# S5 scan in the mixer phase: demodulation combine moved to the Pool engine, with double-buffered `dem`/`v_y` and a reordered Vector, Pool and Tensor schedule

A Trainium2 kernel in raw Bass, reviewed for correctness before it was run.

## The reference

~~~python
import math
import jax, jax.numpy as jnp
from jax import lax
import numpy as np
D_MODEL = 2048
BATCH = 1
SEQ = 256
DEPTH = 1
MIX_WIDTH = D_MODEL
SSM_WIDTH = MIX_WIDTH // 2
ATTN_WIDTH = MIX_WIDTH - SSM_WIDTH
SSM_GROUP = 16
SSM_GROUPS = SSM_WIDTH // SSM_GROUP
SSM_STATE = 64
HEAD_DIM = 64
N_HEADS = ATTN_WIDTH // HEAD_DIM
Q_BLOCK = 128
D_FF = ((8 * D_MODEL // 3 + 255) // 256) * 256
N_MOD = 6
EPS = 1e-6
DT_MIN = 1e-3
DT_MAX = 1e-1
IN_COLS = SSM_WIDTH + 3 * ATTN_WIDTH
kernel_name = "hybrid_s5_stickbreaking_adaln_block"
def rmsnorm(x, gain):
    xf = x.astype(jnp.float32)
    xf = xf * lax.rsqrt(jnp.mean(xf * xf, axis=-1, keepdims=True) + EPS)
    return (xf * gain.astype(jnp.float32)).astype(x.dtype)
def s5_mixer(u, a_re, a_im, log_dt, b_re, b_im, c_re, c_im, d_skip, w_glu):
    bsz, seqlen, _ = u.shape
    f32 = jnp.float32
    uf = u.astype(f32).reshape(bsz, seqlen, SSM_GROUPS, SSM_GROUP)
    lam = lax.complex(a_re.astype(f32), a_im.astype(f32))
    dt = jnp.exp(log_dt.astype(f32))[:, None]
    lam_bar = jnp.exp(lam * dt)
    b = lax.complex(b_re.astype(f32), b_im.astype(f32))
    b_bar = ((lam_bar - 1.0) / lam)[..., None] * b
    bu = jnp.einsum('blgh,gph->blgp', uf.astype(jnp.complex64), b_bar)
    a = jnp.broadcast_to(lam_bar, bu.shape)
    def combine(left, right):
        a_l, b_l = left
        a_r, b_r = right
        return a_r * a_l, a_r * b_l + b_r
    _, states = lax.associative_scan(combine, (a, bu), axis=1)
    c = lax.complex(c_re.astype(f32), c_im.astype(f32))
    y = jnp.einsum('ghp,blgp->blgh', c, states).real + d_skip.astype(f32) * uf
    y = jax.nn.gelu(y.reshape(bsz, seqlen, SSM_WIDTH))
    y = y * jax.nn.sigmoid(y @ w_glu.astype(f32))
    return y.astype(u.dtype)
def stick_breaking_attention(q, k, v):
    bsz, seqlen, nh, dh = q.shape
    nblk = seqlen // Q_BLOCK
    f32 = jnp.float32
    qf = q.astype(f32) * (1.0 / math.sqrt(dh))
    kf = k.astype(f32)
    vf = v.astype(f32)
    qb = qf.reshape(bsz, nblk, Q_BLOCK, nh, dh).transpose(1, 0, 3, 2, 4)
    key_pos = jnp.arange(seqlen)
    def one_block(args):
        q_blk, blk_idx = args
        q_pos = blk_idx * Q_BLOCK + jnp.arange(Q_BLOCK)
        z = jnp.einsum('bhqd,bkhd->bhqk', q_blk, kf)
        past = key_pos[None, :] < q_pos[:, None]
        log_keep = jnp.where(past, jax.nn.log_sigmoid(-z), 0.0)
        after = lax.cumsum(log_keep, axis=3, reverse=True) - log_keep
        log_w = jax.nn.log_sigmoid(z) + after
        w = jnp.where(past, jnp.exp(log_w), 0.0)
        return jnp.einsum('bhqk,bkhd->bhqd', w, vf)
    out = lax.map(one_block, (qb, jnp.arange(nblk)))
    out = out.transpose(1, 0, 3, 2, 4).reshape(bsz, seqlen, nh * dh)
    return out.astype(q.dtype)
def setup_inputs(seed: int = 0) -> dict:
    key = jax.random.key(seed)
    ks = jax.random.split(key, 24)
    f32 = jnp.float32
    nrm = lambda k, shape, s: (jax.random.normal(k, shape, f32) * s)
    x = jax.random.normal(ks[0], (BATCH, SEQ, D_MODEL), f32)
    c = jax.random.normal(ks[1], (BATCH, D_MODEL), f32)
    w_ada = nrm(ks[2], (DEPTH, D_MODEL, N_MOD * D_MODEL), D_MODEL ** -0.5)
    b_ada = nrm(ks[3], (DEPTH, N_MOD * D_MODEL), 0.01)
    g_mix = 1.0 + nrm(ks[4], (DEPTH, D_MODEL), 0.02)
    w_in = nrm(ks[5], (DEPTH, D_MODEL, IN_COLS), D_MODEL ** -0.5)
    a_re = -0.5 + nrm(ks[6], (DEPTH, SSM_GROUPS, SSM_STATE), 0.01)
    a_im = (math.pi * jnp.arange(SSM_STATE, dtype=f32))[None, None, :] + nrm(ks[7], (DEPTH, SSM_GROUPS, SSM_STATE), 0.01)
    log_dt = jax.random.uniform(ks[8], (DEPTH, SSM_GROUPS), f32, math.log(DT_MIN), math.log(DT_MAX))
    b_re = nrm(ks[9], (DEPTH, SSM_GROUPS, SSM_STATE, SSM_GROUP), (2 * SSM_GROUP) ** -0.5)
    b_im = nrm(ks[10], (DEPTH, SSM_GROUPS, SSM_STATE, SSM_GROUP), (2 * SSM_GROUP) ** -0.5)
    c_re = nrm(ks[11], (DEPTH, SSM_GROUPS, SSM_GROUP, SSM_STATE), SSM_STATE ** -0.5)
    c_im = nrm(ks[12], (DEPTH, SSM_GROUPS, SSM_GROUP, SSM_STATE), SSM_STATE ** -0.5)
    d_skip = nrm(ks[13], (DEPTH, SSM_GROUPS, SSM_GROUP), 1.0)
    w_glu = nrm(ks[14], (DEPTH, SSM_WIDTH, SSM_WIDTH), SSM_WIDTH ** -0.5)
    q_gain = 1.0 + nrm(ks[15], (DEPTH, HEAD_DIM), 0.02)
    k_gain = 1.0 + nrm(ks[16], (DEPTH, HEAD_DIM), 0.02)
    g_ssm_out = 1.0 + nrm(ks[17], (DEPTH, SSM_WIDTH), 0.02)
    g_attn_out = 1.0 + nrm(ks[18], (DEPTH, ATTN_WIDTH), 0.02)
    w_out = nrm(ks[19], (DEPTH, MIX_WIDTH, D_MODEL), MIX_WIDTH ** -0.5)
    g_ffn = 1.0 + nrm(ks[20], (DEPTH, D_MODEL), 0.02)
    w_gate = nrm(ks[21], (DEPTH, D_MODEL, D_FF), D_MODEL ** -0.5)
    w_up = nrm(ks[22], (DEPTH, D_MODEL, D_FF), D_MODEL ** -0.5)
    w_down = nrm(ks[23], (DEPTH, D_FF, D_MODEL), D_FF ** -0.5)
    return {"x": x, "c": c, "w_ada": w_ada, "b_ada": b_ada, "g_mix": g_mix, "w_in": w_in,
            "a_re": a_re, "a_im": a_im, "log_dt": log_dt, "b_re": b_re, "b_im": b_im,
            "c_re": c_re, "c_im": c_im, "d_skip": d_skip, "w_glu": w_glu,
            "q_gain": q_gain, "k_gain": k_gain, "g_ssm_out": g_ssm_out, "g_attn_out": g_attn_out,
            "w_out": w_out, "g_ffn": g_ffn, "w_gate": w_gate, "w_up": w_up, "w_down": w_down}
def reference(x, c, w_ada, b_ada, g_mix, w_in, a_re, a_im, log_dt, b_re, b_im, c_re, c_im,
              d_skip, w_glu, q_gain, k_gain, g_ssm_out, g_attn_out, w_out, g_ffn, w_gate,
              w_up, w_down):
    bsz, seqlen, _ = x.shape
    h = x
    cond = jax.nn.silu(c.astype(jnp.float32))
    for layer in range(DEPTH):
        mod = (cond @ w_ada[layer].astype(jnp.float32) + b_ada[layer].astype(jnp.float32)).astype(x.dtype)
        shift_m, scale_m, gate_m, shift_f, scale_f, gate_f = jnp.split(mod[:, None, :], N_MOD, axis=-1)
        xm = rmsnorm(h, g_mix[layer]) * (1.0 + scale_m) + shift_m
        proj = xm @ w_in[layer]
        u, q, k, v = jnp.split(proj, [SSM_WIDTH, SSM_WIDTH + ATTN_WIDTH, SSM_WIDTH + 2 * ATTN_WIDTH], axis=-1)
        y_ssm = s5_mixer(u, a_re[layer], a_im[layer], log_dt[layer], b_re[layer], b_im[layer],
                         c_re[layer], c_im[layer], d_skip[layer], w_glu[layer])
        q = rmsnorm(q.reshape(bsz, seqlen, N_HEADS, HEAD_DIM), q_gain[layer])
        k = rmsnorm(k.reshape(bsz, seqlen, N_HEADS, HEAD_DIM), k_gain[layer])
        v = v.reshape(bsz, seqlen, N_HEADS, HEAD_DIM)
        y_attn = stick_breaking_attention(q, k, v)
        mixed = jnp.concatenate([rmsnorm(y_ssm, g_ssm_out[layer]),
                                 rmsnorm(y_attn, g_attn_out[layer])], axis=-1)
        h = h + gate_m * (mixed @ w_out[layer])
        xf = rmsnorm(h, g_ffn[layer]) * (1.0 + scale_f) + shift_f
        ffn = (jax.nn.silu(xf @ w_gate[layer]) * (xf @ w_up[layer])) @ w_down[layer]
        h = h + gate_f * ffn
    return h
_drawn_inputs = setup_inputs
def setup_inputs(seed=0):
    import zlib
    import numpy as np
    out = dict(_drawn_inputs(seed))
    spreads = {}
    factors = {'b_ada': 3.413,
     'g_mix': 5.591,
     'a_re': 8.0,
     'q_gain': 8.0,
     'k_gain': 8.0,
     'g_ssm_out': 7.675,
     'g_attn_out': 7.515,
     'g_ffn': 4.33}
    for name, (base, spread) in spreads.items():
        noise = np.random.default_rng([zlib.crc32(name.encode()), seed]).standard_normal(out[name].shape)
        drawn = base * np.exp(spread * noise) if base else spread * noise
        out[name] = __import__('jax').numpy.asarray(drawn.astype(out[name].dtype))
    for name, factor in factors.items():
        out[name] = (out[name] * factor).astype(out[name].dtype)
    return out
~~~

## The kernel before

This version passed the check below.

Parts that the change does not touch are left out, as marked.

~~~python
import math
from contextlib import ExitStack
import numpy as np
import concourse.bass as bass
from concourse import mybir
P = 128
D = 2048
T = 256
KD = D // P
SW = 1024
KS = SW // P
GROUPS, GH, NS = 64, 16, 64
ST = GROUPS * NS // P
DH = 64
FF = 5632
KF = FF // P
NMOD = 6 * D
EPS = 1e-6
TC = 128
NC = T // TC
CK, CW = 2, 512
RAW, SPL, ADA = 8, 4, 4
FB = CW // P
IN_B, IN_C = 4 * SW // CW, KD // CK
GLU_B, GLU_C = SW // CW, KS // CK
OUT_B, OUT_C = D // CW, KD // CK
UP_B, UP_C = 2 * FF // CW, KD // CK
DN_B, DN_C = D // CW, KF // CK
# ... lines 29 to 32 left out
ALL_C = DN_C0 + DN_B * DN_C
# ... lines 34 to 37 left out
ADA_G = NMOD // CW
ADA_C = KD // CK
ADA_T = (3, 6)
# ... lines 41 to 51 left out
PRE = Ada(0, 2 * D // CW, True)
INP = Ada(PRE.count, IN_B, False, PRE)
MID = Ada(INP.g0 + INP.count, OUT_B, False, INP)
UPG = Ada(MID.g0 + MID.count, 4, False, MID)
def build(nc, a):
    f32, f32r, bf16, i32 = mybir.dt.float32, mybir.dt.float32r, mybir.dt.bfloat16, mybir.dt.int32
    ALU, ACT, AX = mybir.AluOpType, mybir.ActivationFunctionType, mybir.AxisListType
# ... lines 59 to 65 left out
    with ctx:
        def sb(name, shape, dt=f32):
            return ctx.enter_context(nc.sbuf_tensor(name, shape, dt))
        def sem(name):
            return ctx.enter_context(nc.semaphore(name))
# ... lines 71 to 76 left out
        xs = sb("xs", [P, KD, 2 * T], f32r)
        ar_at = (nc.sbuf_base + 31) // 32 * 32
        hid = sb("hid", [P, KF, 2 * T], f32r)
        ident = sb("ident", [P, P])
# ... lines 81 to 96 left out
        def over(name, base, at, shape, dt=f32):
            return nc.alloc_sbuf_tensor_at(name, shape, dt, offset=base + 4 * at)
        tabs = over("tabs", ar_at, 0, [P, 2, ST, TC])
        uqkv = over("uqkv", ar_at, 8192, [P, 32, T])
        b_bar = over("b_bar", ar_at, 16384, [P, 2, ST, GH])
        ada_acc = over("ada_acc", ar_at, 17408, [P, 2, CW])
        ada_raw = over("ada_raw", ar_at, 18432, [P, ADA, CK, CW])
        x_tok = over("x_tok", ar_at, 8192, [P, 2, D])
        x_n = over("x_n", ar_at, 8192, [P, KD, T])
        b_raw = over("b_raw", ar_at, 12288, [P, 2, ST, GH])
        rows = over("rows", ar_at, 13312, [P, 2, P])
        ldt = over("ldt", ar_at, 13568, [P, GROUPS])
        tiny = over("tiny", ar_at, 13632, [P, 24, ST])
        tiny_i = over("tiny_i", ar_at, 14400, [P, ST], i32)
        nrm = over("nrm", ar_at, 14432, [P, T])
        sqx = over("sqx", ar_at, 14720, [P, 2, 2, T])
        ptiny = over("ptiny", ar_at, 15744, [P, 2, ST])
        btmp = over("btmp", ar_at, 10240, [P, 2, ST, GH])
        ptmp = over("ptmp", lo_at, 0, [P, 2, ST, TC // 2])
        pre_raw = over("pre_raw", xs_at, 0, [P, ADA_C, CK, CW])
        c_raw = over("c_raw", xs_at, 0, [P, KS, 2, NS])
        bx = over("bx", xs_at, 1024, [P, 2, 4, 2, GH])
        cx = over("cx", xs_at, 1280, [P, 2, 2, NS])
        bc = over("bc", xs_at, 1536, [P, 2, 4, P])
        dem = over("dem", xs_at, 2560, [P, 4, T])
        v_y = over("v_y", xs_at, 3584, [P, 2, T])
        carry = over("carry", xs_at, 4096, [P, 4])
        rem = over("rem", xs_at, 4128, [P, 4, T])
        u_st = over("u_st", xs_at, 5152, [P, 2, T])
        qk_n = over("qk_n", xs_at, 5664, [P, 2, T])
        v_st = over("v_st", xs_at, 6176, [P, T])
        qk_a = over("qk_a", xs_at, 6688, [P, 2, T])
        qk_r = over("qk_r", xs_at, 7200, [P, 2, T])
        sp = over("sp", ar_at, 18432, [P, 2, 3, P])
        w_t = over("w_t", ar_at, 19200, [P, 2, 3, P])
        v_t = over("v_t", ar_at, 19968, [P, 2, 2, P])
        glu_z = over("glu_z", ar_at, 12288, [P, 2, T])
        glu_s = over("glu_s", ar_at, 12800, [P, 2, T])
        mix_f = over("mix_f", ar_at, 13312, [P, 2, 2, T])
        msq = over("msq", ar_at, 14336, [P, 2, 2, T])
        rs2 = over("rs2", ar_at, 15360, [P, 2, 2, T])
        ffn_f = over("ffn_f", ar_at, 8192, [P, 2, 2, T])
        out_s = over("out_s", xs_at, 0, [P, 2, 2, CW])
        h_out = over("h_out", xs_at, 2048, [P, 2, FB, T])
        acc = ctx.enter_context(nc.psum_tensor("acc", [P, 8, 512], f32))
        def ps(bank, lo_=0, n=512):
            return acc[:, bank, lo_:lo_ + n]
        rows_in, x_in, b_in, c_in, out_done = sem("rows_in"), sem("x_in"), sem("b_in"), sem("c_in"), sem("out_done")
        raw_full = [sem(f"raw_full{s}") for s in range(RAW)]
# ... lines 146 to 151 left out
        ada_mac, ada_pe = sem("ada_mac"), sem("ada_pe")
        ada_sum, mod_ready = sem("ada_sum"), sem("mod_ready")
        cols_ready = sem("cols_ready")
        dve_const = sem("dve_const")
        rows_t, vec_ready, cs_ready, lam_ready = sem("rows_t"), sem("vec_ready"), sem("cs_ready"), sem("lam_ready")
        dve_chain, pool_chain, act_chain = sem("dve_chain"), sem("pool_chain"), sem("act_chain")
        tab_ready, bbar_ready, den_ready = sem("tab_ready"), sem("bbar_ready"), sem("den_ready")
        xt_ps, xt_ready, sqx_ready, ssx_ready = sem("xt_ps"), sem("xt_ready"), sem("sqx_ready"), sem("ssx_ready")
        sqx_used, rx_ready = sem("sqx_used"), sem("rx_ready")
        xf_ready, xhi_ready, xlo_ready = sem("xf_ready"), sem("xhi_ready"), sem("xlo_ready")
        cneg = sem("cneg")
        bcx_ready, bc_ps, bc_ready, u_ready = sem("bcx_ready"), sem("bc_ps"), sem("bc_ready"), sem("u_ready")
        bu_ready, bu_used, s5_chain = sem("bu_ready"), sem("bu_used"), sem("s5_chain")
        rem_ready, rem_used, y_ready = sem("rem_ready"), sem("rem_used"), sem("y_ready")
        qsq_ready, qss_ready, qr_ready, qn_chain = sem("qsq_ready"), sem("qss_ready"), sem("qr_ready"), sem("qn_chain")
        qt_ready, qrn_ready, qkn_ready = sem("qt_ready"), sem("qrn_ready"), sem("qkn_ready")
        vst_ready, vt_ps, vt_ready = sem("vst_ready"), sem("vt_ps"), sem("vt_ready")
        z_ready, ln_ready, sp_ready, zs_ready, w_ready = sem("z_ready"), sem("ln_ready"), sem("sp_ready"), sem("zs_ready"), sem("w_ready")
        act_z = sem("act_z")
        av_ready, attn_ready = sem("av_ready"), sem("attn_ready")
        gelu_ready, yhi_ready, ylo_ready = sem("gelu_ready"), sem("yhi_ready"), sem("ylo_ready")
        sig_ready, y2_ready = sem("sig_ready"), sem("y2_ready")
        msq_ready, msq_used, mr_ready = sem("msq_ready"), sem("msq_used"), sem("mr_ready")
        mr_done = sem("mr_done")
        mf_ready, mhi_ready, mlo_ready = sem("mf_ready"), sem("mhi_ready"), sem("mlo_ready")
# ... lines 177 to 185 left out
        def ada_slot(ph, i, c):
            if ph is PRE:
                return pre_raw[:, c, :, :], pre_full[c], i * 16 + 16
            return ada_raw[:, c % ADA, :, :], ada_full[c % ADA], \
                (i + (ph.g0 - PRE.count)) * (16 * ADA_C // ADA) + 16 * (c // ADA + 1)
        @block.sync
        def _(sp_):
            def weights(first_chunk, k, slot, src, cols):
                sp_.dma_start(raw[:, slot, :, cols[0]:cols[1]], src).then_inc(raw_full[slot], 16)
            def ada_chunk(ph, i, c):
                ring = ADA_C if ph is PRE else ADA
                first = isinstance(i, int) and i == 0
                if c < ring and ph in (MID, UPG):
                    sp_.wait_ge(ada_mac, ph.v0)
                    sp_.wait_ge(ada_pe, ph.t0)
                if c >= ring or not first:
                    tensor, value = ph.used(i, c - ring) if c >= ring else ph.used(i - 1, c - ring + ADA_C)
                    sp_.wait_ge(ada_pe if tensor else ada_mac, value)
                dst, full = (pre_raw[:, c, :, :], pre_full[c]) if ph is PRE else (ada_raw[:, c % ADA, :, :], ada_full[c % ADA])
                sp_.dma_start(dst, w_ada[c, :, :, ds((i + ph.g0) * CW, CW)]).then_inc(full, 16)
            def row(i, at, n, src):
                sp_.dma_start(rows[at:at + n, i, :], src).then_inc(rows_in, 16)
# ... lines 208 to 235 left out
            with sp_.Fori(1, IN_B) as b:
                for c in range(IN_C):
                    sp_.wait_ge(lo_ready, b * IN_C + c - RAW + 1)
                    sp_.dma_start(raw[:, c, :, :], w_in[c, :, :, ds(b * CW, CW)]).then_inc(raw_full[c], 16)
                    ada_chunk(INP, b, c)
            for c in range(GLU_B * GLU_C):
# ... lines 242 to 245 left out
            for i, name in enumerate(("c_re", "c_im")):
                sp_.dma_start(c_raw[:, :, i, :], a[name].rearrange("(f g) h n -> (g h) f n", f=KS)).then_inc(c_in, 16)
            for n in range(OUT_B * OUT_C):
                b, c = divmod(n, OUT_C)
                sp_.wait_ge(lo_ready, OUT_C0 + n - RAW + 1)
                sp_.dma_start(raw[:, c, :, :], w_out[(c + KS // CK) % OUT_C, :, :, b * CW:(b + 1) * CW]).then_inc(raw_full[c], 16)
                if n == OUT_C - 1:
                    sp_.wait_ge(attn_ready, KS + 1)
                    for c_ in range(ADA_C):
                        ada_chunk(MID, 0, c_)
                elif b:
                    ada_chunk(MID, b, c)
            def up_block(b):
                for c in range(UP_C):
                    sp_.wait_ge(lo_ready, b * UP_C + (UP_C0 + c - RAW + 1))
                    for w, cols in ((w_gate, (0, 256)), (w_up, (256, 512))):
                        sp_.dma_start(raw[:, c, :, cols[0]:cols[1]], w[c, :, :, ds(b * 256, 256)]).then_inc(raw_full[c], 16)
            with sp_.Fori(0, 4) as g:
                for half in range(2):
# ... lines 265 to 279 left out
        def _(pool):
            n = [0]
            def link(ins):
                n[0] += 1
                ins.then_inc(pool_chain, 1)
                pool.wait_ge(pool_chain, n[0])
            g = nc.gpsimd
            link(g.memset(ident[:, :], 0.0))
# ... lines 288 to 308 left out
            g.memset(eps[:, 4:5], 1.5).then_inc(cols_ready, 1)
            pool.wait_ge(vec_ready, 2)
            tn = [4]
            def new():
# ... lines 313 to 322 left out
            MAGIC = 12582912.0
# ... lines 324 to 374 left out
            stt(im_, em, 1.0, sn, ALU.add, ALU.mult)
            pool.wait_ge(den_ready, 1)
            tt(tiny[:, 2, :], re_, a_re, ALU.mult)
            tt(t0, im_, a_im, ALU.mult)
# ... lines 379 to 384 left out
            decay = vec2[:, 40:72]
            g.tensor_scalar(decay, em, 1.0, None, ALU.add, ALU.bypass).then_inc(lam_ready, 1)
            cosp, sinp = tabs[:, 0, :, :], tabs[:, 1, :, :]
            def unit(j):
                c_, s_ = cosp[:, :, j], sinp[:, :, j]
# ... lines 390 to 399 left out
            w = 1
            while w < TC:
                p0, p1 = ptmp[:, 0, :, 0:w], ptmp[:, 1, :, 0:w]
                c0, s0, c1, s1 = cosp[:, :, 0:w], sinp[:, :, 0:w], cosp[:, :, w:2 * w], sinp[:, :, w:2 * w]
                cn, sn = (x[:, :, w - 1:w].to_broadcast([P, ST, w]) for x in (cosp, sinp))
                link(g.tensor_tensor(p0, c0, cn, ALU.mult))
                link(g.tensor_tensor(p1, s0, sn, ALU.mult))
                link(g.tensor_tensor(c1, p0, p1, ALU.subtract))
                link(g.tensor_tensor(p0, c0, sn, ALU.mult))
                link(g.tensor_tensor(p1, s0, cn, ALU.mult))
                link(g.tensor_tensor(s1, p0, p1, ALU.add))
                w *= 2
                unit(w - 1)
            pool.sem_inc(tab_ready, 1)
            def low(value, slot, s):
                pool.wait_ge(hi_ready, value + 1)
                g.tensor_tensor(lo[:, s, :, :], raw[:, slot, :, :], hi[:, s, :, :].bitcast(f32), ALU.subtract).then_inc(lo_ready, 1)
            with pool.Fori(0, IN_B) as b:
                for c in range(IN_C):
                    low(b * IN_C + c, c % RAW, c % SPL)
            for c in range(SPL):
                low(GLU_C0 + c, c, c)
            pool.wait_ge(chunk_done, SPL + GLU_C0)
            pool.wait_ge(c_in, 32)
            link(g.tensor_scalar(c_raw[:, :, 1, :], c_raw[:, :, 1, :], -1.0, None, ALU.mult))
            pool.wait_ge(bbar_ready, 1)
            with pool.Fori(0, KS) as ft:
                pool.wait_ge(bc_ps, ft + 1)
                pool.wait_ge(cols_ready, 2)
                for q in range(2):
                    g.tensor_tensor(bx[:, :, :, q, :], b_bar[:, :, ds(ft * 4, 4), :],
                                    head_ones[:, 127 * q:127 * q + 1].unsqueeze(2).unsqueeze(3).to_broadcast([P, 2, 4, GH]),
                                    ALU.mult).then_inc(bcx_ready, 1)
                for q in range(2):
                    g.tensor_tensor(cx[:, :, q, :], c_raw[:, ds(ft, 1), :, :].rearrange("p o r n -> p (o r) n"),
                                          grp[:, q:q + 1].unsqueeze(2).to_broadcast([P, 2, NS]), ALU.mult).then_inc(bcx_ready, 1)
                pool.wait_ge(qt_ready, ft + 1)
                g.tensor_tensor(qk_a[:, :, :], qk_a[:, :, :], qk_r[:, :, :], ALU.mult).then_inc(qn_chain, 1)
                pool.wait_ge(qn_chain, ft * 2 + 1)
                g.tensor_tensor(qk_a[:, :, :], eps[:, 4:5].unsqueeze(2).to_broadcast([P, 2, T]), qk_a[:, :, :],
                                ALU.subtract).then_inc(qn_chain, 1)
                pool.wait_ge(qn_chain, ft * 2 + 2)
                g.tensor_tensor(qk_r[:, :, :], qk_r[:, :, :], qk_a[:, :, :], ALU.mult).then_inc(qrn_ready, 1)
            for c in range(SPL, RAW):
                low(GLU_C0 + c, c, c % SPL)
            for first, count in ((OUT_C0, OUT_B), (UP_C0, UP_B), (DN_C0, DN_B * DN_C // RAW)):
                with pool.Fori(0, count) as b:
                    for c in range(RAW):
                        low(b * RAW + (first + c), c, c % SPL)
        @block.scalar
        def _(act):
            s = nc.scalar
            n = [0]
            def link(ins):
                n[0] += 1
                ins.then_inc(act_chain, 1)
# ... lines 456 to 482 left out
            for c in range(SPL, IN_C):
                high(c, c, 16)
            with act.Fori(1, IN_B) as b:
                for c in range(IN_C):
                    high(b * IN_C + c, c, b * 16 + 16)
# ... lines 488 to 492 left out
            def copies(ft, par):
                s.activation(u_st[:, par, :].unsqueeze(1), uqkv[:, ds(ft, 1), :], ACT.Copy).then_inc(u_ready, 1)
                s.activation(v_st[:, :].unsqueeze(1), uqkv[:, ds(ft + 3 * KS, 1), :], ACT.Copy).then_inc(vst_ready, 1)
                if not (isinstance(ft, int) and ft == 0):
                    act.wait_ge(qrn_ready, ft)
                s.activation(qk_a[:, :, :].unsqueeze(2), heads[:, 1:3, ds(ft, 1), :], ACT.Square).then_inc(qsq_ready, 1)
            def bc_copy(ft, par):
                act.wait_ge(bc_ps, ft + 2)
# ... lines 501 to 506 left out
            def norm_exp(ft, par, links):
# ... lines 508 to 510 left out
                s.activation(v_t[:, par, :, :], ps(2, 0, T), ACT.Copy).then_inc(vt_ready, 1)
            def mixer(ft, par, last=False):
                z = acc[:, 0:2, 0:384]
                spv = sp[:, :, :, :].rearrange("p h m t -> p h (m t)")
# ... lines 515 to 528 left out
                act.wait_ge(av_ready, ft * 2 + 3)
                s.activation(uqkv[:, ds(ft + KS, 1), :], ps(3, 0, T).unsqueeze(1), ACT.Copy).then_inc(attn_ready, 1)
            act.wait_ge(cols_ready, 2)
            copies(0, 0)
# ... lines 533 to 546 left out
            def mixed_high(j):
                t0 = (2 * j + KS) % KD
                act.wait_ge(mf_ready, j + 1)
                s.activation(xs[:, t0:t0 + 2, 0:T], mix_f[:, j % 2, :, :], ACT.Copy).then_inc(mhi_ready, 1)
            act.wait_ge(attn_ready, KS + 1)
            for j in range(4):
                square(j, uqkv[:, KS + 2 * j:KS + 2 * j + 2, :])
# ... lines 554 to 579 left out
            def h_square(j2, q):
                act.wait_ge(h_ready, j2 * 4 + (2 * q + 2))
                act.wait_ge(fsq_used, j2 * 2 + (q + 1))
                s.activation(msq[:, q, :, :], resid[:, ds(j2 * 4 + 2 * q, 2), :], ACT.Square).then_inc(fsq_ready, 1)
            with act.Fori(1, OUT_B) as b:
                for c in range(OUT_C):
# ... lines 586 to 588 left out
            UP_FULL = 16 * (UP_C0 // RAW)
# ... lines 590 to 601 left out
            def hidden_silu(blk):
                act.wait_ge(acc_free, blk * FB + (FB + UP_B0 * FB + 2))
                s.activation(act_tmp[:, :, :], ps(4), ACT.Silu).then_inc(g_act, 1)
            def hidden_high(blk, tile):
                act.wait_ge(h_prod, blk + 1)
                act.wait_ge(cols_ready, 2)
                s.activation(hid[:, tile, 0:T], act_tmp[:, :, :], ACT.Copy).then_inc(hid_hi, 1)
            with act.Fori(1, UP_B) as b:
                for c in range(UP_C):
# ... lines 611 to 617 left out
            DN_FULL = UP_FULL + 32 * UP_B
# ... lines 619 to 632 left out
        def _(pe):
# ... lines 634 to 638 left out
            pe.sem_inc(ot_ps, 4)
            def chunk(value, c, rhs, blk=None, last=False):
                pe.wait_ge(lo_ready, value + 1)
                for f in range(FB):
# ... lines 643 to 715 left out
            pe.wait_ge(tab_ready, 1)
            def bu(par, i, ft):
                pe.wait_ge(bu_used, ft * 4 + (i + 1))
                r = slice(32 * i, 32 * i + 32)
                for q in range(2):
                    ins = mm(ps(4 + i % 2, q * T, T), bc[r, par, q, :], u_st[r, par, :], start=q == 0, stop=True, skip_group_check=True)
                ins.then_inc(bu_ready, 1)
            def c_y(par, i, ft):
                pe.wait_ge(rem_ready, ft * 4 + (i + 1))
                for q in range(4):
# ... lines 726 to 728 left out
            def scores(h, ft):
# ... lines 730 to 733 left out
                mm(zz(0, P), ident_b[:, :], mask_b[:, :], start=False, stop=False, skip_group_check=True)
                return mm(zz(256, P), ident_b[:, :], mask_b[:, :], start=False, stop=True, skip_group_check=True)
            def keep(h):
                mm(ps(h, 0, 256), neg_tri[:, :], sp[:, h, 0:2, :], start=False, stop=False, skip_group_check=True)
                mm(ps(h, P, P), neg_ones[:, :], sp[:, h, 2, :], start=False, stop=False, skip_group_check=True)
                return mm(ps(h, 256, P), neg_tri[:, :], sp[:, h, 2, :], start=False, stop=True, skip_group_check=True)
            def values(h, par):
                hr = slice(DH * h, DH * h + DH)
                mm(acc[hr, 3, 0:T], v_t[:, par, 0, hr], w_t[:, h, 0:2, :], start=True, stop=False)
                mm(acc[hr, 3, P:T], v_t[:, par, 1, hr], w_t[:, h, 2, :], start=False, stop=True).then_inc(av_ready, 1)
            def prepare(ft):
                pe.wait_ge(bcx_ready, ft * 4 + 4)
                if not (isinstance(ft, int) and ft == 0):
                    pe.wait_ge(vt_ready, ft)
                    pe.wait_ge(qt_ready, ft)
# ... lines 749 to 761 left out
            def sum_sq(bank, j, j0):
                pe.wait_ge(msq_ready, j0 + j + 1)
                for q in range(2):
                    ins = mm(ps(bank, 0, T), ones[:, :], msq[:, (j0 + j) % 2, q, :], start=j + q == 0, stop=j == 3 and q == 1)
                ins.then_inc(msq_used, 1)
            def mixer(ft, par, last=False):
                pe.wait_ge(qkn_ready, ft + 1)
                pe.wait_ge(w_ready, ft + 1)
                scores(0, ft)
                scores(1, ft).then_inc(z_ready, 1)
                if not last:
                    prepare(ft + 1)
                pe.wait_ge(y_ready, ft + 1)
                c_y(par, 0, ft)
                bu(par, 2, ft)
                if not last:
                    value_rows(ft + 1)
                c_y(par, 1, ft)
                bu(par, 3, ft)
                pe.wait_ge(sp_ready, ft + 1)
                keep(0)
                keep(1).then_inc(zs_ready, 1)
                pe.wait_ge(w_ready, ft + 2)
                pe.wait_ge(vt_ready, ft + 1)
                pe.wait_ge(attn_ready, ft + 1)
                for h in range(2):
                    values(h, par)
                c_y(par, 2, ft)
                if not last:
                    pe.wait_ge(u_ready, ft + 2)
                    bu(1 - par, 0, ft + 1)
                    bu(1 - par, 1, ft + 1)
                else:
                    pe.wait_ge(bu_used, KS * 4 + 1)
                    for j in range(4):
                        sum_sq(4, j, 0)
                c_y(par, 3, ft)
            pe.sem_inc(w_ready, 1)
            pe.wait_ge(mod_ready, MID.g0)
            prepare(0)
            value_rows(0)
            pe.wait_ge(u_ready, 1)
            bu(0, 0, 0)
            bu(0, 1, 0)
            mixer(0, 0)
            mixer(1, 1)
            with pe.Fori(1, KS // 2 - 1) as pair:
                for par in range(2):
                    mixer(pair * 2 + par, par)
            mixer(KS - 2, 0)
            mixer(KS - 1, 1, last=True)
            for c in range(GLU_B * GLU_C):
                b = c // GLU_C
                if c < GLU_C:
                    pe.wait_ge(ylo_ready, c + 1)
                chunk(GLU_C0 + c, c, of(xs, 2 * (c % GLU_C)), blk=GLU_B0 + b if c % GLU_C == 0 else None,
                      last=c % GLU_C == GLU_C - 1)
            sum_sq(5, 0, 4)
            sum_sq(5, 1, 4)
            def h_sum(j2, q, first=False, last=False):
                pe.wait_ge(fsq_ready, j2 * 2 + (q + 1))
                for i in range(2):
                    ins = mm(ps(4, 0, T), ones[:, :], msq[:, q, i, :], start=first and i == 0, stop=last and i == 1)
                ins.then_inc(fss_ready if last else fsq_used, 1)
            def out_block(b):
                for c in range(OUT_C):
                    chunk(b * OUT_C + (OUT_C0 + c), c, of(xs, (2 * c + KS) % KD), blk=b + OUT_B0 if c == 0 else None,
                          last=c == OUT_C - 1)
                pe.wait_ge(mod_ready, b + MID.g0)
                mod_group(MID, b, start=True)
            for c in range(OUT_C):
                pe.wait_ge(mlo_ready, c + 1)
                chunk(OUT_C0 + c, c, of(xs, (2 * c + KS) % KD), blk=OUT_B0 if c == 0 else None, last=c == OUT_C - 1)
                if c == 0:
                    sum_sq(5, 2, 4)
# ... lines 837 to 884 left out
        def _(dve):
# ... lines 886 to 951 left out
            for j in range(5):
# ... lines 953 to 956 left out
                if j:
                    dve.wait_ge(xhi_ready, j)
                    sl = slice(4 * j - 4, 4 * j)
                    v.tensor_tensor(xs[:, sl, T:2 * T], x_n[:, sl, :], xs[:, sl, 0:T].bitcast(f32), ALU.subtract).then_inc(xlo_ready, 1)
            def bank_wait(f, blk, end_chunk):
                if f < FB - 1:
# ... lines 963 to 965 left out
            def halves(bank):
                return ps(bank).rearrange("p (h t) -> p t h", h=2)
            def projected(b):
                for f in range(FB):
                    bank_wait(f, b, b * IN_C + IN_C)
                    v.tensor_reduce(uqkv[:, ds(b * FB + f, 1), :].rearrange("p o t -> p (o t)"), halves(f), AX.X, ALU.add).then_inc(acc_free, 1)
            ada_chunks(INP, 0)
            projected(0)
            dve.wait_ge(lam_ready, 1)
            dve.wait_ge(b_in, 32)
            f_re = tiny[:, 2, :].unsqueeze(2).to_broadcast([P, ST, GH])
            f_im = tiny[:, 3, :].unsqueeze(2).to_broadcast([P, ST, GH])
            b0, b1 = btmp[:, 0, :, :], btmp[:, 1, :, :]
            link(v.tensor_tensor(b0, b_raw[:, 0, :, :], f_re, ALU.mult))
            link(v.tensor_tensor(b1, b_raw[:, 1, :, :], f_im, ALU.mult))
            link(v.tensor_tensor(b_bar[:, 0, :, :], b0, b1, ALU.subtract))
            link(v.tensor_tensor(b0, b_raw[:, 1, :, :], f_re, ALU.mult))
            link(v.tensor_tensor(b1, b_raw[:, 0, :, :], f_im, ALU.mult))
            v.tensor_tensor(b_bar[:, 1, :, :], b0, b1, ALU.add).then_inc(bbar_ready, 1)
            dve.wait_ge(bbar_ready, 1)
            ada_mods(INP, 0)
            with dve.Fori(1, IN_B) as b:
                ada_chunks(INP, b)
                projected(b)
                ada_mods(INP, b)
            dve.wait_ge(tab_ready, 1)
            gains = vec2[:, 104:106]
            link(v.tensor_scalar(gains[:, 0:1], gains[:, 0:1], math.sqrt(2), None, ALU.mult, ALU.bypass))
            link(v.tensor_scalar(gains[:, 1:2], gains[:, 1:2], math.sqrt(2 * DH), None, ALU.mult, ALU.bypass))
            NCH = 15
            def s5_tile(ft, i):
                tile = ft * 4 + i
                base = tile * NCH
                k = [0]
                def step(ins):
                    k[0] += 1
                    ins.then_inc(s5_chain, 1)
                def need(m):
                    dve.wait_ge(s5_chain, base + m)
                tb = [tabs[:, q, ds(tile, 1), :].rearrange("p o t -> p (o t)") for q in range(2)]
                cosb, nsinb = (x.unsqueeze(1).to_broadcast([P, NC, TC]) for x in tb)
                chunked = lambda ap: ap.rearrange("p (c t) -> p c t", c=NC)
                bre, bim = chunked(ps(4 + i % 2, 0, T)), chunked(ps(4 + i % 2, T, T))
                dm = [chunked(dem[:, q, :]) for q in range(4)]
                vre, vim = v_y[:, 0, :], v_y[:, 1, :]
                dve.wait_ge(bu_ready, tile + 1)
                step(v.tensor_tensor(dm[0], bre, cosb, ALU.mult))
                step(v.tensor_tensor(dm[1], bim, nsinb, ALU.mult))
                step(v.tensor_tensor(dm[2], bim, cosb, ALU.mult))
                v.tensor_tensor(dm[3], bre, nsinb, ALU.mult).then_inc(bu_used, 1)
                need(2)
                step(v.tensor_tensor(vre, dem[:, 0, :], dem[:, 1, :], ALU.subtract))
                dve.wait_ge(bu_used, tile + 3)
                step(v.tensor_tensor(vim, dem[:, 2, :], dem[:, 3, :], ALU.add))
                rr = vec2[:, ds(tile + 40, 1)].to_broadcast([P, TC])
                need(4)
                step(v.tensor_tensor_scan(vre[:, 0:TC], rr, vre[:, 0:TC], 0.0, ALU.mult, ALU.add))
                need(5)
                step(v.tensor_tensor_scan(vim[:, 0:TC], rr, vim[:, 0:TC], 0.0, ALU.mult, ALU.add))
                c128, s128 = tb[0][:, TC - 1:TC], tb[1][:, TC - 1:TC]
                lre, lim = vre[:, TC - 1:TC], vim[:, TC - 1:TC]
                need(6)
                step(v.tensor_scalar(carry[:, 1:2], lre, s128, None, ALU.mult, ALU.bypass))
                need(7)
                step(v.tensor_scalar(carry[:, 0:1], lim, s128, None, ALU.mult, ALU.bypass))
                need(8)
                step(v.scalar_tensor_tensor(carry[:, 3:4], lim, c128, carry[:, 1:2], ALU.mult, ALU.subtract))
                need(9)
                step(v.scalar_tensor_tensor(carry[:, 2:3], lre, c128, carry[:, 0:1], ALU.mult, ALU.add))
                need(10)
                step(v.tensor_tensor_scan(vim[:, TC:T], rr, vim[:, TC:T], carry[:, 3:4], ALU.mult, ALU.add))
                need(11)
                step(v.tensor_tensor_scan(vre[:, TC:T], rr, vre[:, TC:T], carry[:, 2:3], ALU.mult, ALU.add))
                dve.wait_ge(rem_used, tile + 1)
                yre, yim = chunked(vre), chunked(vim)
                rm = [chunked(rem[:, q, :]) for q in range(4)]
                need(12)
                step(v.tensor_tensor(rm[1], yim, nsinb, ALU.mult))
                step(v.tensor_tensor(rm[3], yim, cosb, ALU.mult))
                need(13)
                v.scalar_tensor_tensor(rm[2], yre, -1.0, nsinb, ALU.mult, ALU.mult)
                v.tensor_tensor(rm[0], yre, cosb, ALU.mult).then_inc(rem_ready, 1)
                assert k[0] == NCH, k
            def qk_vr(ft):
                dve.wait_ge(qr_ready, ft + 1)
                v.scalar_tensor_tensor(qk_a[:, :, :], ps(7).rearrange("p (m t) -> p m t", m=2), DH * EPS, qk_r[:, :, :],
                                       ALU.add, ALU.mult).then_inc(qt_ready, 1)
            def qk_norm(ft):
                dve.wait_ge(qrn_ready, ft + 1)
                for m in range(2):
                    ins = v.scalar_tensor_tensor(qk_n[:, m, :].unsqueeze(1), uqkv[:, ds(ft + KS * (m + 1), 1), :], gains[:, m:m + 1],
                                                 qk_r[:, m, :].unsqueeze(1), ALU.mult, ALU.mult)
                    ins.then_inc(qkn_ready if m else dve_const, 1)
            def s5_out(ft):
                dve.wait_ge(rem_used, ft * 4 + 5)
                ut = uqkv[:, ds(ft, 1), :].rearrange("p o t -> p (o t)")
                v.scalar_tensor_tensor(ut, ut, vec2[:, ds(ft + 32, 1)], ps(6, 0, T), ALU.mult, ALU.add).then_inc(y_ready, 1)
            def mixer(ft, first=False, last=False):
                s5_tile(ft, 0)
                if not first:
                    s5_out(ft - 1)
                s5_tile(ft, 1)
                if not last:
                    qk_vr(ft + 1)
                dve.wait_ge(ln_ready, ft + 1)
                v.scalar_tensor_tensor(sp[:, :, :, :].rearrange("p h m t -> p h (m t)"), acc[:, 0:2, 0:384], 0.0,
                                       sp[:, :, :, :].rearrange("p h m t -> p h (m t)"), ALU.max, ALU.add).then_inc(sp_ready, 1)
                s5_tile(ft, 2)
                if not last:
                    qk_norm(ft + 1)
                s5_tile(ft, 3)
            dve.sem_inc(rem_used, 1)
            qk_vr(0)
            qk_norm(0)
            mixer(0, first=True)
            mixer(1)
            with dve.Fori(1, KS // 2 - 1) as pair:
                for par in range(2):
                    mixer(pair * 2 + par)
            mixer(KS - 2)
            mixer(KS - 1, last=True)
            s5_out(KS - 1)
            for j in range(4):
                dve.wait_ge(yhi_ready, j + 1)
                sl = slice(2 * j, 2 * j + 2)
                v.tensor_tensor(xs[:, sl, T:2 * T], uqkv[:, sl, :], xs[:, sl, 0:T].bitcast(f32), ALU.subtract).then_inc(ylo_ready, 1)
            gw = vec2[:, 16:32]
            link(v.tensor_scalar(gw, gw, math.sqrt(SW), None, ALU.mult, ALU.bypass))
            dve.wait_ge(mr_ready, 1)
            link(newton(rs2[:, 1, 0, :], rs2[:, 1, 1, :], ps(4, 0, T), SW * EPS))
            dve.sem_inc(mr_done, 1)
            def mixed(j, kind):
                if j >= 2:
                    dve.wait_ge(mlo_ready, j - 1)
                t0 = (2 * j + KS) % KD
                for q in range(2):
                    v.scalar_tensor_tensor(mix_f[:, j % 2, q, :], uqkv[:, t0 + q, :], gw[:, t0 + q:t0 + q + 1], rs2[:, kind, 0, :],
                                           ALU.mult, ALU.mult).then_inc(mf_ready if q else dve_const, 1)
            def mixed_low(j):
                t0 = (2 * j + KS) % KD
                dve.wait_ge(mf_ready, j + 1)
                dve.wait_ge(mhi_ready, j + 1)
                v.tensor_tensor(xs[:, t0:t0 + 2, T:2 * T], mix_f[:, j % 2, :, :], xs[:, t0:t0 + 2, 0:T].bitcast(f32),
                                ALU.subtract).then_inc(mlo_ready, 1)
            def mix(first, kind):
                mixed(first, kind)
# ... lines 1112 to 1145 left out
            def ffn_in(j):
# ... lines 1147 to 1152 left out
                for q in range(2):
                    kt = 2 * j + q
                    v.tensor_scalar(ffn_f[:, j % 2, q, :], ffn_f[:, j % 2, q, :], mods[:, 3 * KD + kt:3 * KD + kt + 1], None,
                                    ALU.add, ALU.bypass).then_inc(ff_ready if q else dve_const, 1)
            ffn_in(0)
            for j in range(KD // 2):
# ... lines 1159 to 1162 left out
                v.tensor_tensor(xs[:, 2 * j:2 * j + 2, T:2 * T], ffn_f[:, j % 2, :, :], xs[:, 2 * j:2 * j + 2, 0:T].bitcast(f32),
                                ALU.subtract).then_inc(flo_ready, 1)
            def hidden(b):
                end = b * UP_C + (UP_C0 + UP_C)
# ... lines 1167 to 1176 left out
                tl = ds(b * 2, 2)
                v.tensor_tensor(hid[:, tl, T:2 * T], act_tmp[:, :, :], hid[:, tl, 0:T].bitcast(f32), ALU.subtract).then_inc(hid_lo, 1)
            with dve.Fori(0, 4) as g:
                ada_chunks(UPG, g, 0, 4)
# ... lines 1181 to 1198 left out
_VEC = ["c", "b_ada", "g_mix", "log_dt", "q_gain", "k_gain", "g_ssm_out", "g_attn_out", "g_ffn"]
_MAT = ["x", "w_ada", "w_in", "a_re", "a_im", "b_re", "b_im", "c_re", "c_im", "d_skip", "w_glu", "w_out",
        "w_gate", "w_up", "w_down"]
def kernel(**inputs):
# ... lines 1203 to 1208 left out
    for name in _VEC + _MAT:
# ... lines 1210 to 1212 left out
        args[name] = nc.dram_tensor(f"in_{name}", v.shape, _mybir.dt.from_np(v.dtype), kind="ExternalInput").ap()
    args["out"] = nc.dram_tensor("out_h", (T, D), _mybir.dt.float32, kind="ExternalOutput").ap()
# ... lines 1215 to 1218 left out
~~~

## The change

The change takes the two combining operations of each S5 tile (`dem0 - dem1`, `dem2 + dem3`) off the Vector engine and gives them to Pool. It splits `s5_tile` into `s5_turn`, the four PSUM multiplies, and `s5_scan`, the recurrence and re-modulation. `dem` and `v_y` get two buffers each, so the multiplies of the next tile run before the scan of the current one. TensorE issues its `bu` matmuls earlier to feed this pipeline, and Pool's q/k Newton step and B/C block building are interleaved with the new `turned` calls.

~~~diff
--- before.py
+++ after.py
@@ -117,10 +117,9 @@
         c_raw = over("c_raw", xs_at, 0, [P, KS, 2, NS])
         bx = over("bx", xs_at, 1024, [P, 2, 4, 2, GH])
         cx = over("cx", xs_at, 1280, [P, 2, 2, NS])
         bc = over("bc", xs_at, 1536, [P, 2, 4, P])
-        dem = over("dem", xs_at, 2560, [P, 4, T])
-        v_y = over("v_y", xs_at, 3584, [P, 2, T])
+        v_y = over("v_y", xs_at, 2560, [P, 2, 2, T])
         carry = over("carry", xs_at, 4096, [P, 4])
         rem = over("rem", xs_at, 4128, [P, 4, T])
         u_st = over("u_st", xs_at, 5152, [P, 2, T])
         qk_n = over("qk_n", xs_at, 5664, [P, 2, T])
@@ -129,8 +128,9 @@
         qk_r = over("qk_r", xs_at, 7200, [P, 2, T])
         sp = over("sp", ar_at, 18432, [P, 2, 3, P])
         w_t = over("w_t", ar_at, 19200, [P, 2, 3, P])
         v_t = over("v_t", ar_at, 19968, [P, 2, 2, P])
+        dem = over("dem", ar_at, 20480, [P, 2, 4, T])
         glu_z = over("glu_z", ar_at, 12288, [P, 2, T])
         glu_s = over("glu_s", ar_at, 12800, [P, 2, T])
         mix_f = over("mix_f", ar_at, 13312, [P, 2, 2, T])
         msq = over("msq", ar_at, 14336, [P, 2, 2, T])
@@ -160,9 +160,9 @@
         sqx_used, rx_ready = sem("sqx_used"), sem("rx_ready")
         xf_ready, xhi_ready, xlo_ready = sem("xf_ready"), sem("xhi_ready"), sem("xlo_ready")
         cneg = sem("cneg")
         bcx_ready, bc_ps, bc_ready, u_ready = sem("bcx_ready"), sem("bc_ps"), sem("bc_ready"), sem("u_ready")
-        bu_ready, bu_used, s5_chain = sem("bu_ready"), sem("bu_used"), sem("s5_chain")
+        bu_ready, bu_used, v_ready, s5_chain = sem("bu_ready"), sem("bu_used"), sem("v_ready"), sem("s5_chain")
         rem_ready, rem_used, y_ready = sem("rem_ready"), sem("rem_used"), sem("y_ready")
         qsq_ready, qss_ready, qr_ready, qn_chain = sem("qsq_ready"), sem("qss_ready"), sem("qr_ready"), sem("qn_chain")
         qt_ready, qrn_ready, qkn_ready = sem("qt_ready"), sem("qrn_ready"), sem("qkn_ready")
         vst_ready, vt_ps, vt_ready = sem("vst_ready"), sem("vt_ps"), sem("vt_ready")
@@ -422,9 +422,9 @@
             pool.wait_ge(chunk_done, SPL + GLU_C0)
             pool.wait_ge(c_in, 32)
             link(g.tensor_scalar(c_raw[:, :, 1, :], c_raw[:, :, 1, :], -1.0, None, ALU.mult))
             pool.wait_ge(bbar_ready, 1)
-            with pool.Fori(0, KS) as ft:
+            def bc_blocks(ft):
                 pool.wait_ge(bc_ps, ft + 1)
                 pool.wait_ge(cols_ready, 2)
                 for q in range(2):
                     g.tensor_tensor(bx[:, :, :, q, :], b_bar[:, :, ds(ft * 4, 4), :],
@@ -432,15 +432,32 @@
                                     ALU.mult).then_inc(bcx_ready, 1)
                 for q in range(2):
                     g.tensor_tensor(cx[:, :, q, :], c_raw[:, ds(ft, 1), :, :].rearrange("p o r n -> p (o r) n"),
                                           grp[:, q:q + 1].unsqueeze(2).to_broadcast([P, 2, NS]), ALU.mult).then_inc(bcx_ready, 1)
+            def refine(ft):
                 pool.wait_ge(qt_ready, ft + 1)
                 g.tensor_tensor(qk_a[:, :, :], qk_a[:, :, :], qk_r[:, :, :], ALU.mult).then_inc(qn_chain, 1)
                 pool.wait_ge(qn_chain, ft * 2 + 1)
                 g.tensor_tensor(qk_a[:, :, :], eps[:, 4:5].unsqueeze(2).to_broadcast([P, 2, T]), qk_a[:, :, :],
                                 ALU.subtract).then_inc(qn_chain, 1)
                 pool.wait_ge(qn_chain, ft * 2 + 2)
                 g.tensor_tensor(qk_r[:, :, :], qk_r[:, :, :], qk_a[:, :, :], ALU.mult).then_inc(qrn_ready, 1)
+            def turned(tile, par):
+                pool.wait_ge(bu_used, tile + 3)
+                g.tensor_tensor(v_y[:, par, 0, :], dem[:, par, 0, :], dem[:, par, 1, :], ALU.subtract).then_inc(v_ready, 1)
+                g.tensor_tensor(v_y[:, par, 1, :], dem[:, par, 2, :], dem[:, par, 3, :], ALU.add).then_inc(v_ready, 1)
+            bc_blocks(0)
+            refine(0)
+            turned(0, 0)
+            with pool.Fori(0, KS - 1) as ft:
+                bc_blocks(ft + 1)
+                turned(ft * 4 + 1, 1)
+                turned(ft * 4 + 2, 0)
+                refine(ft + 1)
+                turned(ft * 4 + 3, 1)
+                turned(ft * 4 + 4, 0)
+            for i in range(1, 4):
+                turned(4 * (KS - 1) + i, i % 2)
             for c in range(SPL, RAW):
                 low(GLU_C0 + c, c, c % SPL)
             for first, count in ((OUT_C0, OUT_B), (UP_C0, UP_B), (DN_C0, DN_B * DN_C // RAW)):
                 with pool.Fori(0, count) as b:
@@ -770,27 +787,28 @@
                 scores(0, ft)
                 scores(1, ft).then_inc(z_ready, 1)
                 if not last:
                     prepare(ft + 1)
+                bu(par, 2, ft)
                 pe.wait_ge(y_ready, ft + 1)
                 c_y(par, 0, ft)
-                bu(par, 2, ft)
+                bu(par, 3, ft)
                 if not last:
                     value_rows(ft + 1)
                 c_y(par, 1, ft)
-                bu(par, 3, ft)
                 pe.wait_ge(sp_ready, ft + 1)
                 keep(0)
                 keep(1).then_inc(zs_ready, 1)
                 pe.wait_ge(w_ready, ft + 2)
                 pe.wait_ge(vt_ready, ft + 1)
                 pe.wait_ge(attn_ready, ft + 1)
                 for h in range(2):
                     values(h, par)
-                c_y(par, 2, ft)
                 if not last:
                     pe.wait_ge(u_ready, ft + 2)
                     bu(1 - par, 0, ft + 1)
+                c_y(par, 2, ft)
+                if not last:
                     bu(1 - par, 1, ft + 1)
                 else:
                     pe.wait_ge(bu_used, KS * 4 + 1)
                     for j in range(4):
@@ -991,59 +1009,60 @@
             dve.wait_ge(tab_ready, 1)
             gains = vec2[:, 104:106]
             link(v.tensor_scalar(gains[:, 0:1], gains[:, 0:1], math.sqrt(2), None, ALU.mult, ALU.bypass))
             link(v.tensor_scalar(gains[:, 1:2], gains[:, 1:2], math.sqrt(2 * DH), None, ALU.mult, ALU.bypass))
-            NCH = 15
-            def s5_tile(ft, i):
+            NCH = 8
+            def chunked(ap):
+                return ap.rearrange("p (c t) -> p c t", c=NC)
+            def table(tile):
+                tb = [tabs[:, q, ds(tile, 1), :].rearrange("p o t -> p (o t)") for q in range(2)]
+                return tb, [x.unsqueeze(1).to_broadcast([P, NC, TC]) for x in tb]
+            def s5_turn(ft, i):
+                tile = ft * 4 + i
+                _, (cosb, nsinb) = table(tile)
+                bre, bim = chunked(ps(4 + i % 2, 0, T)), chunked(ps(4 + i % 2, T, T))
+                dm = [chunked(dem[:, i % 2, q, :]) for q in range(4)]
+                dve.wait_ge(bu_ready, tile + 1)
+                v.tensor_tensor(dm[0], bre, cosb, ALU.mult)
+                v.tensor_tensor(dm[1], bim, nsinb, ALU.mult)
+                v.tensor_tensor(dm[2], bim, cosb, ALU.mult)
+                v.tensor_tensor(dm[3], bre, nsinb, ALU.mult).then_inc(bu_used, 1)
+            def s5_scan(ft, i):
                 tile = ft * 4 + i
                 base = tile * NCH
                 k = [0]
                 def step(ins):
                     k[0] += 1
                     ins.then_inc(s5_chain, 1)
                 def need(m):
                     dve.wait_ge(s5_chain, base + m)
-                tb = [tabs[:, q, ds(tile, 1), :].rearrange("p o t -> p (o t)") for q in range(2)]
-                cosb, nsinb = (x.unsqueeze(1).to_broadcast([P, NC, TC]) for x in tb)
-                chunked = lambda ap: ap.rearrange("p (c t) -> p c t", c=NC)
-                bre, bim = chunked(ps(4 + i % 2, 0, T)), chunked(ps(4 + i % 2, T, T))
-                dm = [chunked(dem[:, q, :]) for q in range(4)]
-                vre, vim = v_y[:, 0, :], v_y[:, 1, :]
-                dve.wait_ge(bu_ready, tile + 1)
-                step(v.tensor_tensor(dm[0], bre, cosb, ALU.mult))
-                step(v.tensor_tensor(dm[1], bim, nsinb, ALU.mult))
-                step(v.tensor_tensor(dm[2], bim, cosb, ALU.mult))
-                v.tensor_tensor(dm[3], bre, nsinb, ALU.mult).then_inc(bu_used, 1)
-                need(2)
-                step(v.tensor_tensor(vre, dem[:, 0, :], dem[:, 1, :], ALU.subtract))
-                dve.wait_ge(bu_used, tile + 3)
-                step(v.tensor_tensor(vim, dem[:, 2, :], dem[:, 3, :], ALU.add))
+                tb, (cosb, nsinb) = table(tile)
+                vre, vim = v_y[:, i % 2, 0, :], v_y[:, i % 2, 1, :]
                 rr = vec2[:, ds(tile + 40, 1)].to_broadcast([P, TC])
-                need(4)
+                dve.wait_ge(v_ready, tile * 2 + 2)
                 step(v.tensor_tensor_scan(vre[:, 0:TC], rr, vre[:, 0:TC], 0.0, ALU.mult, ALU.add))
-                need(5)
                 step(v.tensor_tensor_scan(vim[:, 0:TC], rr, vim[:, 0:TC], 0.0, ALU.mult, ALU.add))
                 c128, s128 = tb[0][:, TC - 1:TC], tb[1][:, TC - 1:TC]
                 lre, lim = vre[:, TC - 1:TC], vim[:, TC - 1:TC]
+                need(1)
+                step(v.tensor_scalar(carry[:, 1:2], lre, s128, None, ALU.mult, ALU.bypass))
+                need(2)
+                step(v.tensor_scalar(carry[:, 0:1], lim, s128, None, ALU.mult, ALU.bypass))
+                need(3)
+                step(v.scalar_tensor_tensor(carry[:, 3:4], lim, c128, carry[:, 1:2], ALU.mult, ALU.subtract))
+                need(4)
+                step(v.scalar_tensor_tensor(carry[:, 2:3], lre, c128, carry[:, 0:1], ALU.mult, ALU.add))
+                need(5)
+                step(v.tensor_tensor_scan(vim[:, TC:T], rr, vim[:, TC:T], carry[:, 3:4], ALU.mult, ALU.add))
                 need(6)
-                step(v.tensor_scalar(carry[:, 1:2], lre, s128, None, ALU.mult, ALU.bypass))
-                need(7)
-                step(v.tensor_scalar(carry[:, 0:1], lim, s128, None, ALU.mult, ALU.bypass))
-                need(8)
-                step(v.scalar_tensor_tensor(carry[:, 3:4], lim, c128, carry[:, 1:2], ALU.mult, ALU.subtract))
-                need(9)
-                step(v.scalar_tensor_tensor(carry[:, 2:3], lre, c128, carry[:, 0:1], ALU.mult, ALU.add))
-                need(10)
-                step(v.tensor_tensor_scan(vim[:, TC:T], rr, vim[:, TC:T], carry[:, 3:4], ALU.mult, ALU.add))
-                need(11)
                 step(v.tensor_tensor_scan(vre[:, TC:T], rr, vre[:, TC:T], carry[:, 2:3], ALU.mult, ALU.add))
                 dve.wait_ge(rem_used, tile + 1)
                 yre, yim = chunked(vre), chunked(vim)
                 rm = [chunked(rem[:, q, :]) for q in range(4)]
-                need(12)
-                step(v.tensor_tensor(rm[1], yim, nsinb, ALU.mult))
-                step(v.tensor_tensor(rm[3], yim, cosb, ALU.mult))
-                need(13)
+                need(7)
+                v.tensor_tensor(rm[1], yim, nsinb, ALU.mult)
+                v.tensor_tensor(rm[3], yim, cosb, ALU.mult)
+                need(8)
                 v.scalar_tensor_tensor(rm[2], yre, -1.0, nsinb, ALU.mult, ALU.mult)
                 v.tensor_tensor(rm[0], yre, cosb, ALU.mult).then_inc(rem_ready, 1)
                 assert k[0] == NCH, k
             def qk_vr(ft):
@@ -1060,24 +1079,29 @@
                 dve.wait_ge(rem_used, ft * 4 + 5)
                 ut = uqkv[:, ds(ft, 1), :].rearrange("p o t -> p (o t)")
                 v.scalar_tensor_tensor(ut, ut, vec2[:, ds(ft + 32, 1)], ps(6, 0, T), ALU.mult, ALU.add).then_inc(y_ready, 1)
             def mixer(ft, first=False, last=False):
-                s5_tile(ft, 0)
+                s5_turn(ft, 1)
+                s5_scan(ft, 0)
                 if not first:
                     s5_out(ft - 1)
-                s5_tile(ft, 1)
+                s5_turn(ft, 2)
+                s5_scan(ft, 1)
                 if not last:
                     qk_vr(ft + 1)
                 dve.wait_ge(ln_ready, ft + 1)
                 v.scalar_tensor_tensor(sp[:, :, :, :].rearrange("p h m t -> p h (m t)"), acc[:, 0:2, 0:384], 0.0,
                                        sp[:, :, :, :].rearrange("p h m t -> p h (m t)"), ALU.max, ALU.add).then_inc(sp_ready, 1)
-                s5_tile(ft, 2)
+                s5_turn(ft, 3)
+                s5_scan(ft, 2)
                 if not last:
                     qk_norm(ft + 1)
-                s5_tile(ft, 3)
+                    s5_turn(ft + 1, 0)
+                s5_scan(ft, 3)
             dve.sem_inc(rem_used, 1)
             qk_vr(0)
             qk_norm(0)
+            s5_turn(0, 0)
             mixer(0, first=True)
             mixer(1)
             with dve.Fori(1, KS // 2 - 1) as pair:
                 for par in range(2):
~~~

## The check

The check is the build for the chip, then a run in the instruction-level simulator with its race detector on. The run must end, and the outputs must be finite and agree with the reference within bounds. The ways it can end:

A. it passes
B. a data race: two accesses to the same memory (SBUF, PSUM or DRAM) that nothing orders, a PSUM bank conflict among them
C. a semaphore race: a wait that different increments can meet, or an increment or clear that is not ordered with a wait and can change what the wait sees
D. deadlock or hang: instructions wait on each other for ever, whether the build finds the cycle, the simulator stops, or the run times out
E. NaN or inf turns up in an output or on the way
F. wrong values: finite, but they differ from the reference by more than the check allows
G. a read of memory that was never written or still holds another tile's data, or an access out of bounds
H. the build refuses the kernel: no space, an operand or instruction that the hardware rules do not allow, or a check of the builder such as low-precision accumulation
I. the chip stops the program with an error

## The review, before the run

**1. `dem` under `ada_raw` (least trusted).** `dem` covers words 20480..22528 of the `hid` area, exactly to its end (44·512 = 22528). `ada_raw` covers 18432..22528 in slots of 1024, so `dem[0]` is slot 2 and `dem[1]` is slot 3. The earlier mixer overlays `sp`, `w_t` and `v_t` touched only slots 0 and 1.
- Entry: the last INP readers of slots 2 and 3 are on the Vector engine. `s5_turn(0, 0)` waits for `bu_ready` 1. That `bu` follows all INP work in TensorE order and `pe.wait_ge(mod_ready, MID.g0)`. Safe.
- Exit: `attn_ready` KS+1 alone does not cover Pool's last read of `dem[1]`. At n = 7, however, sync first waits for `lo_ready` ≥ `OUT_C0 + 7 - 8 + 1` = `OUT_C0`. That needs `low(GLU_C0 + 7)`, which Pool runs after `turned(31, 1)`. Safe.

**2. `dem` reuse.** `s5_turn(t)` overwrites what `turned(t-2)` reads. On Vector, turn(t) always follows scan(t-2), which waited for `v_ready` ≥ 2(t-2)+2. The order is turn 0, turn 1, scan 0, turn 2, scan 1, turn 3, scan 2, turn 4, scan 3. Safe.

**3. `v_y` reuse.** `turned(t)` waits for `bu_used` ≥ t+3. The starting credit is 2, as the old wait `tile + 3` and the TensorE wait `tile + 1` show, so this means turn(t) has finished. Turn(t) follows the last reads of scan(t-2) on the same in-order engine. Safe.

**4. `v_y` address.** Words 2560..3584 of `xs` are the old `dem` range. Pool's first write follows `bu`, hence every input-projection matmul. Later `xs` writers must already have waited out the old `dem`. Scan 31 waits for Pool before `s5_out(KS - 1)`, so a gate on that output also covers Pool.

**5. Counts.**
- `v_ready`: two increments per tile, waited at 2·tile+2; Pool is the only incrementer.
- `s5_chain`: eight steps, `NCH = 8`. needs 1 and 2 cover the first scans, 3 and 4 `carry[1]` and `carry[0]`, 5 and 6 `carry[3]` and `carry[2]`, 7 and 8 the tail scans. need(1) also implies that every chained step of the previous tile is done, so reusing `carry` is safe.
- Pool tiles: 0, then 4ft+1..4ft+4 for ft 0..6 (1..28), then 29..31, with parity i%2. All 32 appear once.
- `bcx_ready` gets 4 per block and `qn_chain` 2 per refine, as before.
- `rem` is still guarded by `rem_used` ≥ tile+1. The unchained `rm[1]` and `rm[3]` precede the `rem_ready` increment on `rm[0]`.

**6. Deadlock.**
- Pool in trip ft: `bc_blocks(ft+1)` needs prepare(ft). turned(4ft+1) and turned(4ft+2) need turns before scan 1. refine(ft+1) needs `qk_vr` after scan 1. turned(4ft+3) needs turn 3 after `sp`. turned(4ft+4) needs the turn after `qk_norm(ft+1)`, which needs that refine. Each scan needs only Pool work already ahead in this order.
- TensorE: bu(ft,2) needs turn(4ft), bu(ft,3) needs turn(4ft+1), and bu(ft+1,0) needs turn(4ft+2), all available. bu(ft+1,0) is issued before `c_y(par, 2, ft)`. That suits Vector, which needs turn(ft+1,0) before scan 3 and so before `c_y` 3.
- prepare(ft+1) now waits behind turned(4ft), whose bu ran in the previous mixer. No cycle.

**7. PSUM.** Banks 4 and 5 still alternate under `bu_used`. The final `KS*4 + 1` = 33 means turn 30 has left bank 4 before `sum_sq`. Bank 6 keeps its `y_ready` guard. `bc` readers of block ft stay in front of prepare(ft+2).

**8. Legality and numerics.** Pool reads and writes SBUF only. Shapes are [128, 256] fp32 and the arithmetic is the same. Every element of `dem` is written before it is read.

The remaining doubt lies in lines not shown: the `xs` writers after the mixer, and the place of the initial `bu_used` credit.

Chances: A 86, B 6, C 2, D 3, E 0.5, F 1, G 0.5, H 1, I 0.
Forecast: A.

## The result

The version passed the check.

## Which parts matter

Each of these was run through the same check:

- the change without its part at lines 443 to 780 (from `for c in range(SPL, RAW):`) of the kernel before: deadlocked ("DeadlockException: Deadlock detected! / simulate(): machine quiescent with 45 timeline(s) still parked — deadlock: /   core 0 I-1566: parked on SemWait { wait: SyncWait { sync_type: semaphore, id: 125, ant_name: Some("hi_ready"), wait_mode: sem_ge_imm, wait_value: Some(69), wait_reg: None }, receive_overhead_ns: 35 }")
- the change without its part at lines 1005 to 1045 (from `tb = [tabs[:, q, ds(tile, 1), :].rearrange("p o t -> p (o t)") for q i`) of the kernel before: was refused by the build ("ValueError: Input dims and shape must have the same length. input_dims = [["p"], ["c", "t"]], input_shape = [128, 4, 256] /   line 1118, in _: mixer(0, first=True) /   line 1098, in mixer: s5_scan(ft, 0)")

## Why

The pass settles this version. The left-out runs show that the parts need each other, but neither isolates one ordering edge, so the reasons below rest on the code.

**`dem`, two buffers.** `turned(t)` on Pool reads what `s5_turn(t)` wrote, behind `pool.wait_ge(bu_used, tile + 3)`. The start credit appears to be 2, so the wait means that turn t has finished. The way back is `dve.wait_ge(v_ready, tile * 2 + 2)` in `s5_scan`. Vector's order is turn 0, turn 1, scan 0, turn 2, scan 1, so turn t always follows scan t-2, which waited for both Pool operations on that buffer. Moving one more turn ahead of the scan would lose this order: with turn 3 ahead of scan 1, nothing shown would keep it from overwriting `dem` under Pool (not run).

**`v_y`, two buffers.** Pool writes tile t only after turn t, and turn t follows the last reads of scan t-2 on Vector. The same wait thus covers read-after-write on `dem` and reuse of `v_y`.

**`dem` over `ada_raw`.** Words 20480 to 22528 are ring slots 2 and 3. Sync refills them for MID at n = 7, after `sp_.wait_ge(lo_ready, OUT_C0 + n - RAW + 1)`, which is `OUT_C0`. That needs the last `low(GLU_C0 + c, ...)`, which stands after `turned(4 * (KS - 1) + i, i % 2)` in Pool's code. `attn_ready` alone would not cover Pool's last reads.

**Counts.** Pool's tiles are 0, then 1 to 28 in the loop, then 29 to 31, each with parity tile % 2. `v_ready` gets two increments per tile. Eight `step` calls match `NCH = 8`, and `need(1)` to `need(8)` each name the step that wrote the operand.

**Pool's order within a trip.** At least three places are forced:
- `bc_blocks(ft + 1)` must precede `turned(ft * 4 + 2, 0)`. That tile's `bu` stands after `prepare(ft + 1)` on TensorE, which waits for `bcx_ready`.
- `refine(ft + 1)` must follow `turned(ft * 4 + 1, 1)`. It waits for `qk_vr(ft + 1)`, which stands after scan 1 on Vector.
- `refine(ft + 1)` must precede `turned(ft * 4 + 4, 0)`. The turn of that tile stands after `qk_norm(ft + 1)`, which waits for `qrn_ready`.

Swapping any of these pairs would close a cycle of waits (not run).

**First run with a part left out.** The range starts where the `turned` definition and all the Pool calls were inserted, and ends within TensorE's reorder. Without it, `bc_blocks` and `refine` are defined but never called. Pool goes from `pool.wait_ge(bbar_ready, 1)` straight to `low(GLU_C0 + c, c, c % SPL)`. With `GLU_C0` = 64 (8 × 8 chunks; its definition is left out), the first of these waits for 69, which is the printed `hi_ready` wait.

On TensorE, `prepare(0)` stands before `mixer(0, 0)` and waits for `bcx_ready`. On Vector, `qk_norm(0)` stands before `s5_turn(0, 0)` and waits for `qrn_ready`. Nothing printed of that variant increments either, so these are missing producers rather than a cycle. The link from there to `hi_ready` runs through ScalarE lines left out. The run says nothing about TensorE's reorder alone.

**Second run.** The old body slices `dem[:, q, :]`, which in the new layout is the printed `[128, 4, 256]`, and the two-dimensional rearrange refuses it. This shows that layout and use must change together, and nothing about ordering.

**Not settled.** The gates on some later `xs` writers over `v_y`, the producer of `yhi_ready` among them, and the place of the `bu_used` credit are in lines left out; the pass speaks for them only as a whole.

## On a chip

The pass leaves open whether the change gains time on a chip: the Trainium skill's SBUF page says that, of a Vector instruction with two SBUF inputs and a GpSimd instruction that reads SBUF, the second to issue blocks fully until the first finishes, and the scans and the `yim`/`yre` multiplies of `s5_scan` are of that kind beside `turned`. Nothing shown is a chip run.

## The review in hindsight

The review was right, and two steps decided it. The first was to look past `attn_ready` for the end of `dem`: it put n = 7 into sync's wait, got `OUT_C0`, and found that the matching `low` stands after `turned(31, 1)` on Pool. Stopping at "`attn_ready` KS+1 alone does not cover Pool's last read" would have led to a false data race.

The second was writing Vector's order out as "turn 0, turn 1, scan 0, turn 2, scan 1". That one list closed both the `dem` and the `v_y` reuse and supplied the turns needed by the deadlock trace.

The trace placed every Pool call of a loop trip against the Vector or TensorE instruction that it waits for. The doubts it kept, the later `xs` writers and the initial credit, were in lines left out and were named as such. No real flaw shows.

## What to carry to other kernels

When work moves from one engine to another, list each engine's new order and check every call in the new loop against what it waits for; the run without Pool's calls deadlocked, and the wait it printed was a `hi_ready` wait, on none of the semaphores those calls increment. When a buffer gains a dimension, change the layout and every slice together: the old slices of the new `dem` were refused at build. When the engine that last reads an overlaid buffer changes, look again for the gate before the next writer, since a semaphore that covered the old reader may not cover the new one.
